# A change to a kernel

A Trainium2 kernel in raw Bass. Each change is traced through the code before it is run; then its result is given, and at the end why.

## The inputs

From the reference program:

~~~python
D_MODEL = 2048
BATCH = 1
SEQ = 256
DEPTH = 1
GRID_W = 64
CTX_LEN = 256
MIX_WIDTH = D_MODEL
DA_HEADS = 8
DA_QK_DIM = 64
DA_V_DIM = 2 * DA_QK_DIM
DA_WIDTH = DA_HEADS * DA_V_DIM
NA_HEADS = 8
NA_HEAD_DIM = 128
NA_WIDTH = NA_HEADS * NA_HEAD_DIM
NA_WIN_ROWS = 8
NA_WIN_COLS = 16
Q_BLOCK = 128
ROPE_BASE = 10000.0
NORM_EPS = 1e-6
SUBLN_EPS = 1e-5
IN_COLS = 4 * DA_WIDTH + 4 * NA_WIDTH
NA_OFF = 4 * DA_WIDTH
CHUNK = 64
D_MIX = D_MODEL
D_CONV = D_MIX // 2
D_MLSTM = D_MIX - D_CONV
CONV_K = 3
M_HEADS = 8
M_HEAD_DIM = D_MLSTM // M_HEADS
D_IN = 3 * D_CONV + 4 * D_MLSTM + 2 * M_HEADS
PEER_HEADS = 8
N_KEYS = 128
N_EXPERTS = N_KEYS * N_KEYS
PEER_TOPK = 16
PEER_QDIM = 256
PEER_HALF = PEER_QDIM // 2
PEER_BLOCK = 128
ALPHA = (2 * DEPTH) ** 0.25
BETA = (8 * DEPTH) ** -0.25
LN_EPS = 1e-5
_drawn_inputs = setup_inputs
def setup_inputs(seed=0):
    out = dict(first_inputs(seed))
    for name, value in second_inputs(seed + 1).items():
        if name != "x":
            out[name + "_2"] = value
    return out
def setup_inputs(seed=0):
    import zlib
    import numpy as np
    out = dict(_drawn_inputs(seed))
    spreads = {}
    factors = {'norm_g': 8.0,
     'b_mod': 3.572,
     'lam_q1': 8.0,
     'lam_k1': 8.0,
     'lam_q2': 3.851,
     'lam_k2': 8.0,
     'subln_g': 8.0,
     'rpb': 8.0,
     'ln_in_b_2': 4.67,
     'conv_b_2': 8.0,
     'mh_norm_g_2': 5.159,
     'ln1_b_2': 5.065,
     'ln2_b_2': 5.616}
    for name, (base, spread) in spreads.items():
        noise = np.random.default_rng([zlib.crc32(name.encode()), seed]).standard_normal(out[name].shape)
        drawn = base * np.exp(spread * noise) if base else spread * noise
        out[name] = __import__('jax').numpy.asarray(drawn.astype(out[name].dtype))
    for name, factor in factors.items():
        out[name] = (out[name] * factor).astype(out[name].dtype)
    return out
~~~

## The kernel

This version passes the check below. Parts that the changes do not touch are left out, as marked.

~~~python
import concourse.bass as bass
from concourse import mybir
from contextlib import ExitStack, contextmanager
T = 256
D = 2048
P = 128
KT = D // P
TT = T // P
WA = 1024
HEADS = 8
SLAB = 1024
LAMBDA_INIT = 0.2
MASKED = -1e30
# ... lines 14 to 20 stand in the diff
C_KEEP, C_ALL = 512, 1224
H_OFFSET = 212960
@contextmanager
def loop(eng, count, step=1):
    with eng.Fori(0, count // step) as i:
        yield i * step if step > 1 else i
def peer_block_kernel(nc, io):
    F, R = mybir.dt.float32, mybir.dt.float32r
# ... lines 29 to 37 left out
    def sem(name):
        used.append(nc.alloc_semaphore(name=name))
        return used[-1]
# ... lines 41 to 51 left out
    with ctx:
# ... lines 53 to 55 left out
        w_hi = [keep(f"w_hi{i}", [P, SLAB], R) for i in range(2)]
        w_lo = [keep(f"w_lo{i}", [P, SLAB], R) for i in range(2)]
        raw_ready = [lasting_sem(f"raw_ready{i}") for i in range(NRAW)]
        hi_ready = lasting_sem("hi_ready")
        lo_ready = lasting_sem("lo_ready")
        multiplied = lasting_sem("multiplied")
        HALVES = [slice(0, SLAB // 2), slice(SLAB // 2, SLAB)]
        def halves(reg, m):
            return 2 * m if reg is None else reg * 2 + 2 * m
        def past(reg, n, scale=1):
            return n if reg is None else (reg if scale == 1 else reg * scale) + n
        def pairs(eng, before, body, items=2 * HEADS):
            before()
            step = 2 * items // HEADS
            with loop(eng, HEADS - 2, 2) as h:
                for e in range(step):
                    body(h, e)
            for e in range(items - step, items):
                body(None, e)
        def wait_multiplied(eng, reg, n):
            eng.wait_ge(multiplied, halves(reg, n) + 4)
# ... lines 77 to 97 left out
        def round_slab(act, reg, m):
            raw_wait(act, (reg, m))
            for x, half in enumerate(HALVES):
                act.wait_ge(multiplied, halves(reg, m) + (x + 1))
                act.activation(w_hi[m % 2][:, half], raw[:, m % NRAW, half], ACT.Copy).then_inc(hi_ready, 1)
        def split_slab(dve, reg, m):
            for x, half in enumerate(HALVES):
                dve.wait_ge(hi_ready, halves(reg, m) + (x + 1))
                dve.tensor_tensor(w_lo[m % 2][:, half], raw[:, m % NRAW, half], w_hi[m % 2][:, half].bitcast(F),
                                  ALU.subtract).then_inc(lo_ready, 1)
        def carry(eng):
            eng.sem_inc(passed, 1)
# ... lines 110 to 113 left out
        def feature_slab(pe, out, reg, m, half, x_hi, x_lo, cols):
            for k in range(8):
                if k % 4 == 0:
                    pe.wait_ge(lo_ready, halves(reg, m) + (k // 4 + 1))
                c = slice(k * P, (k + 1) * P)
                kk = 8 * half + k
                last = mm3(pe, out, (w_hi[m % 2][:, c], w_lo[m % 2][:, c]),
                           (x_hi[:, kk, cols], x_lo[:, kk, cols]), kk == 0, kk == KT - 1)
                if k % 4 == 3:
                    last.then_inc(multiplied, 1)
        def token_slab(pe, outs, reg, m, g, x_hi, x_lo):
            for k in range(2):
                pe.wait_ge(lo_ready, halves(reg, m) + (k + 1))
                c = slice(k * 512, (k + 1) * 512)
                kk = 2 * g + k
                for t, out in enumerate(outs):
                    tok = slice(t * P, (t + 1) * P)
                    last = mm3(pe, out, (x_hi[:, kk, tok], x_lo[:, kk, tok]),
                               (w_hi[m % 2][:, c], w_lo[m % 2][:, c]), kk == 0, kk == KT - 1)
                last.then_inc(multiplied, 1)
        PS = ctx.enter_context(nc.psum_tensor("PS", [P, 8, 512], F))
        cst = keep("cst", [P, C_KEEP])
        ident = cst[:, C_IDENT:C_IDENT + P]
# ... lines 137 to 141 left out
        g_blanked = lasting_sem("g_blanked")
# ... lines 143 to 146 left out
        def bcast(row):
            return bass.AP(row.tensor, row.offset, [[0, P], [1, row.shape[-1]]])
        chains = {}
        def chain(eng, name):
            if name not in chains:
                chains[name] = [sem(name), 0]
            def step(instruction):
                chains[name][1] += 1
                instruction.then_inc(chains[name][0], 1)
                eng.wait_ge(chains[name][0], chains[name][1])
# ... lines 157 to 163 stand in the diff
        src_in2 = lambda n: io["w_in2_s"][n]
        src_out2 = lambda n: io["w_out2_s"][n]
        src_wq = lambda n: io["wq_s"][n]
        src_u = lambda n: io["u_s"][n]
        v_view = io["v"].rearrange("(i j) (a c) -> (j a) i c", j=N_KEYS, a=2)
        src_v = lambda n: v_view[n]
        src_v_end = lambda n: v_view[N_V - 4 + (0, 2, 1, 3)[n - (N_V - 4)]]
# ... lines 171 to 177 stand in the diff
        BANKS = (0, 1, 2, 3)
        def transpose_z(pe, src, b, z_tr, from_act, from_dve):
# ... lines 180 to 186 left out
        def first_products(pe, out, src, m, x_hi, x_lo, z_tr, from_act, from_dve, parted):
            for b in range(5):
                transpose_z(pe, src, b, z_tr, from_act, from_dve)
            for b in range(KT // 2):
                half, k0 = b // 4, 2 * b % 8
                pe.wait_ge(parted, b + 1)
                if k0 % 4 == 0:
                    pe.wait_ge(lo_ready, 2 * (m + half) + (k0 // 4 + 1))
                for k in (k0, k0 + 1):
                    c = slice(k * P, (k + 1) * P)
                    kk = 8 * half + k
                    last = mm3(pe, out, (w_hi[(m + half) % 2][:, c], w_lo[(m + half) % 2][:, c]),
                               (x_hi[:, kk, :], x_lo[:, kk, :]), kk == 0, kk == KT - 1)
                if k0 % 4 == 2:
                    last.then_inc(multiplied, 1)
                if b < 3:
                    transpose_z(pe, src, b + 5, z_tr, from_act, from_dve)
        def affine_act(act, b, y, g, z_tr, parted, from_act):
# ... lines 205 to 207 left out
            for k in range(2):
                kk = 2 * b + k
# ... lines 210 to 212 left out
        def affine_dve(dve, b, y, g, z_tr, parted, from_dve):
# ... lines 214 to 216 left out
            for k in range(2):
                kk = 2 * b + k
# ... lines 219 to 221 left out
        def head_act(act, y, g, x_hi, m, z_tr, from_act, from_dve, head_hi, parted):
            def hi(b):
                act.wait_ge(from_dve if b % 2 else from_act, b // 2 + 1)
                act.activation(x_hi[:, 2 * b:2 * b + 2, :], y[:, b % 4, :, :], ACT.Copy).then_inc(head_hi, 1)
# ... lines 226 to 288 left out
        with ExitStack() as first:
            def buf(name, shape, dt=F, where=first):
                return where.enter_context(nc.sbuf_tensor(name, shape, dt))
# ... lines 292 to 327 left out
                    def _(sp):
                        sp.dma_start(cin[:, :, :], io["c_cols"]).then_inc(c_in, 16)
                        load_slabs(sp, src_mod, 0, 0, NRAW)
                        load_slabs(sp, src_mod, 0, NRAW, N_MOD)
                        load_slabs(sp, src_a, base["a"], 0, NRAW)
                    @blk.gpsimd
                    def _(pool):
                        clear_last_stage(pool)
                        small_load(pool, cst[:, :], io["consts"][:, 0:C_KEEP])
                        small_load(pool, csta[:, :], io["consts"][:, C_KEEP:C_ALL])
                        small_load(pool, bm[:, :], io["mod_cols"])
                        small_load(pool, lamv[:, :, :].rearrange("p a b -> p (a b)"), bcast(io["lam_in"]))
                        with loop(pool, KT) as k:
                            pool.wait_ge(x_round, k + 1)
                            pool.tensor_tensor(x_lo[:, k, :], xT[:, k, :], x_hi[:, k, :].bitcast(F), ALU.subtract)
# ... lines 343 to 438 left out
            def weigh_a(dve, step, g, mean, root):
                part = (1.0 - LAMBDA_INIT) ** 2
# ... lines 441 to 459 left out
            def project(half_name, q_sb, k_sb, v_sb, g_sb, rope, nxt, ph, more_loads):
                n = half_name
                m0 = base[n]
                src = src_a if n == "a" else src_b
                acc_free, copied, permuted, perm_free, mean, root = (
                    sem(f"{x}_{n}") for x in ("acc_free", "copied", "permuted", "perm_free", "mean", "root"))
# ... lines 466 to 468 left out
                else:
                    diag = o_b[:, 0, 0:512].rearrange("p (b c) -> p b c", b=4)
                    diag_made, gate_mm, gate_out = (sem(x) for x in ("diag_made", "gate_mm", "gate_out"))
                with stage() as blk:
                    @blk.sync
                    def _(sp):
                        load_slabs(sp, src, base[n], NRAW, N_WIN_A)
                        load_slabs(sp, nxt[0], nxt[1], 0, NRAW)
                    @blk.gpsimd
                    def _(pool):
                        clear_last_stage(pool)
                        more_loads(pool)
                    @blk.scalar
                    def _(act):
                        act.sem_inc(acc_free, 2)
                        for part, dst, width in ((0, q_sb, T), (1, k_sb, 2 * T)):
                            m1 = m0 + 16 * part
                            with loop(act, HEADS, 2) as j:
                                for u in range(2):
                                    round_slab(act, j * 2, m1 + 2 * u + 1)
                                    round_slab(act, j * 2, m1 + 2 * u + 2)
                                    wait_multiplied(act, j * 2, m1 + 2 * u + 2)
                                    if not rope:
                                        act.activation(dst[:, j + u, :], PS[:, u, 0:width], ACT.Copy).then_inc(acc_free, 1)
                                        continue
                                    act.wait_ge(perm_free, j + (8 * part + u + 1))
                                    if part:
                                        act.activation(dst[:, j + u, T:2 * T], PS[:, u, T:2 * T], ACT.Copy)
                                    act.activation(staged[:, u, :], PS[:, u, 0:T], ACT.Copy).then_inc(acc_free, 1)
                        for part, dst, nt in ((2, v_sb, 4), (3, g_sb, 2)):
# ... lines 499 to 505 stand in the diff
                                        act.activation(ss[:, 0, :, :], ss[:, 1, :, :], ACT.Sqrt).then_inc(root, 1)
                                    gq = (8 * c + g) // 2 - 1
                                    if n == "b" and part == 3 and g % 2 == 0 and 0 <= gq < 2:
                                        act.wait_ge(gate_mm, gq + 1)
                                        act.activation(gate_b[:, gq * 512:(gq + 1) * 512], PS[:, 6 + gq % 2, :], ACT.Copy)\
                                           .then_inc(gate_out, 1)
                                wait_multiplied(act, None, m1 + 8)
# ... lines 513 to 517 left out
                    def _(dve):
                        if rope:
                            dve.sem_inc(perm_free, 2)
                        step = chain(dve, f"dve_{n}")
                        rotated = sem(f"rotated_{n}")
                        for part, dst in ((0, q_sb), (1, k_sb)):
                            m1 = m0 + 16 * part
                            with loop(dve, HEADS, 2) as j:
                                for s in range(4):
                                    split_slab(dve, j * 2, m1 + s + 1)
                                for u in range(2 if rope else 0):
                                    dve.wait_ge(permuted, j + (8 * part + u + 1))
                                    dve.tensor_tensor(roped[:, u, 0, :], staged[:, u, :], cos_t, ALU.mult)
                                    dve.tensor_tensor(roped[:, u, 1, :], PS[:, 2 + u, 0:T], sin_t, ALU.mult).then_inc(rotated, 1)
# ... lines 532 to 538 stand in the diff
                                    mask_bias(dve, g)
                                weigh_a(dve, step, g, mean, root)
                                if 16 <= g < 20 and g % 2 == 0:
                                    gq = (g - 16) // 2
                                    if gq:
                                        dve.wait_ge(gate_mm, gq)
                                    for b in range(4):
                                        i = dve.tensor_scalar(diag[:, b, :], ident, gateT[:, 4 * gq + b:4 * gq + b + 1], None, ALU.mult)
                                    i.then_inc(diag_made, 1)
                    @blk.tensor
                    def _(pe):
                        for part, cols in ((0, slice(0, T)), (1, slice(0, 2 * T))):
                            m1 = m0 + 16 * part
                            with loop(pe, HEADS, 2) as j:
                                for u in range(2):
                                    pe.wait_ge(acc_free, j + (8 * part + u + 1))
                                    for half in range(2):
                                        feature_slab(pe, PS[:, u, cols], j * 2, m1 + 2 * u + half, half, x_hi, x_lo, cols)
                                for u in range(2 if rope else 0):
                                    pe.wait_ge(acc_free, j + (8 * part + u + 3))
                                    pe.matmul(PS[:, 2 + u, 0:T], perm, staged[:, u, :], start=True, stop=True)\
                                      .then_inc(permuted, 1)
                        for part, nt in ((2, 4), (3, 2)):
                            for c in range(2):
                                m1 = m0 + 16 * part + 8 * c
# ... lines 564 to 570 left out
                                for g in range(8):
                                    token_slab(pe, [PS[:, b0 + t, :] for t in range(nt)], None, m1 + g, g, x_hi, x_lo)
                                    if n == "b" and (part, c) == (3, 0) and g % 2 and g < 4:
                                        gq = g // 2
                                        pe.wait_ge(diag_made, gq + 1)
# ... lines 576 to 578 left out
                                        last.then_inc(gate_mm, 1)
            def gate_slab(pe, reg, s, g0, bank, gate_read):
                n, half = s // 2, s % 2
                if half == 0:
                    pe.wait_ge(gate_read, past(reg, n + 1))
                raw_wait(pe, (None if reg is None else reg * 2, g0 + s))
                for j in range(8):
                    last = pe.matmul(PS[:, bank(n), 0:P], raw[:, (g0 + s) % NRAW, j * P:(j + 1) * P],
                                     cc[:, 8 * half + j, :, :].rearrange("p w c -> p (w c)"),
                                     start=(half == 0 and j == 0), stop=(half == 1 and j == 7))
                last.then_inc(lo_ready, 2)
            def gate_column(dve, reg, n, g0, k0, bank, gate_read):
                dve.wait_ge(lo_ready, past(reg, 2 * g0 + 4 * n + 4, 4))
                k = k0 + n
                at = slice(k, k + 1) if reg is None else ds(reg + k, 1)
                dve.tensor_tensor(gateT[:, at], PS[:, bank(n), 0:1],
                                  bm[:, 32 + k:33 + k] if reg is None else bm[:, ds(reg + (32 + k), 1)],
                                  ALU.add).then_inc(gate_read, 1)
            def attend_a(q_sb, k_sb, v_sb, g_sb, ph):
# ... lines 598 to 611 left out
                with stage() as blk:
                    @blk.sync
                    def _(sp):
                        load_slabs(sp, src_gate, base["gate"], NRAW, N_GATE)
                        load_slabs(sp, src_b, base["b"], 0, NRAW)
# ... lines 617 to 645 left out
                        def start():
                            pe.sem_inc(o_out, 2)
                            pe.sem_inc(multiplied, 2 * N_GATE)
                            score(None, 0)
                            score(None, 1)
                            pe.sem_inc(gate_read, 2)
                            gate_slab(pe, None, 0, g0, bank, gate_read)
# ... lines 653 to 672 left out
                    def _(dve):
# ... lines 674 to 690 left out
                        def item(reg, e):
                            if reg is not None or e + 2 < 2 * HEADS:
                                maxima(reg, e + 2)
                            if reg is not None or e + 1 < 2 * HEADS:
                                weigh(reg, e + 1)
                            if e % 2 == 0:
                                gate_column(dve, reg, e // 2, g0, 0, bank, gate_read)
                        def start():
                            maxima(None, 0)
                            maxima(None, 1)
                            weigh(None, 0)
                        pairs(dve, start, item)
                        dve.wait_ge(o_squared, 1 + 2 * HEADS)
                        dve.wait_ge(o_out, 2 + 2 * HEADS)
                        split_slab(dve, None, base["b"])
                    @blk.scalar
                    def _(act):
# ... lines 708 to 714 left out
                        def head_out(reg, e):
                            t = e % 2
                            act.wait_ge(pv, past(reg, e + 1, 2))
                            head = e // 2 * P
                            feats = slice(head, head + P) if reg is None else ds(reg * P + head, P)
                            act.wait_ge(o_squared, past(reg, e + 1, 2))
                            act.activation(junk[:, :], PS[:, 6, 0:P], ACT.Square,
                                           accum_out=ss[:, 0, past(reg, e // 2), t:t + 1]).then_inc(o_squared, 1)
                            act.activation(o_a[:, t, feats], PS[:, 6, 0:P], ACT.Copy).then_inc(o_out, 1)
                        def item(reg, e):
                            t = e % 2
                            if e:
                                head_out(reg, e - 1)
                            act.wait_ge(attnT, past(reg, e + 1, 2))
                            act.activation(atT[:, t, :], PS[:, 4, :], ACT.Copy).then_inc(attnT_sb, 1)
                            if reg is not None or e + 2 < 2 * HEADS:
                                exponentials(reg, e + 2)
                        exponentials(None, 0)
                        exponentials(None, 1)
                        act.sem_inc(o_squared, 1)
# ... lines 735 to 742 left out
                        act.sem_inc(hi_ready, 2 * N_GATE)
                        round_slab(act, None, base["b"])
            def attend_b(q_sb, k_sb, v_sb, g_sb, bias, ph):
                qs = nc.alloc_sbuf_tensor_at("qs_b", [P, 2, T], F, offset=x_at)
                sc, at_, atT = (nc.alloc_sbuf_tensor_at(x, [P, 2, 512], F, offset=x_at + (2 * i + 1) * 2048)
                                for i, x in enumerate(("sc_b", "at_b", "atT_b")))
                sm = buf("sm_b", [P, 2, 4], F, ph)
                names = ("head_in", "scores", "biased", "mx", "exps", "recips", "attnT", "attnT_sb", "pv", "o_out")
# ... lines 751 to 764 stand in the diff
                        def stage_head(reg, n):
                            pool.tensor_copy(qs[:, n % 2, :], q_sb[:, past(reg, n), :]).then_inc(head_in, 1)
                        pool.sem_inc(head_in, 1)
                        stage_head(None, 1)
                        with loop(pool, HEADS - 2, 2) as h:
                            for n in range(2, 4):
                                pool.wait_ge(scores, h * 2 + 2 * (n - 1))
                                stage_head(h, n)
                    @blk.tensor
                    def _(pe):
                        def score(reg, e):
# ... lines 776 to 782 left out
                            pe.matmul(PS[:, t, :], q[:, w, t * P:(t + 1) * P], k_sb[:, past(reg, e // 2), :],
# ... lines 784 to 794 stand in the diff
                            for c in range(4):
                                last = pe.transpose(PS[:, 4 + t, c * P:(c + 1) * P], at_[:, t, c * P:(c + 1) * P], ident)
# ... lines 797 to 804 stand in the diff
                                head = e // 2 * P
                                feats = slice(head, head + P) if reg is None else ds(reg * P + head, P)
                                last = pe.matmul(PS[:, 6 + t, 0:P], atT[:, t, c * P:(c + 1) * P], v_sb[:, c, feats],
# ... lines 808 to 811 left out
                    def _(dve):
# ... lines 813 to 819 left out
                            dve.tensor_reduce(sm[:, t, 0:1], sc[:, t, :], X, ALU.max, negate=True).then_inc(mx, 1)
# ... lines 821 to 836 stand in the diff
                        def exponential(reg, e):
                            t = e % 2
# ... lines 839 to 862 stand in the diff
                    k_sb = buf(f"k_{n}", [P, HEADS, 2 * T], F, ph)
# ... lines 864 to 866 left out
                    if n == "b":
                        bias = buf("bias", [P, TT, HEADS, T], F, ph)
                        bias_in, blank = sem("bias_in"), sem("blank")
                    def more_loads(pool):
                        if n == "b":
# ... lines 872 to 878 left out
                            wait_multiplied(pool, None, base["b"] + 34)
# ... lines 880 to 882 left out
                                pool.dma_start(g_blank[:, c, :], h_buf[:, 1, :]).then_inc(g_blanked, 16)
# ... lines 884 to 890 stand in the diff
                        if n == "a":
# ... lines 892 to 895 left out
            with ExitStack() as ph:
                oc_hi = buf("oc_hi", [P, KT, T], R, ph)
                oc_lo = buf("oc_lo", [P, KT, T], R, ph)
                final_g = buf("final_g_b", [P, D], F, ph)
                xb = buf("xb", [P, TT, D], F, ph)
# ... lines 901 to 908 stand in the diff
                m0 = base["out"]
                with stage() as blk:
                    @blk.sync
                    def _(sp):
                        load_slabs(sp, src_out, base["out"], NRAW, N_OUT)
                        load_slabs(sp, src_in2, base["in2"], 0, NRAW)
# ... lines 915 to 920 stand in the diff
                        pool.wait_ge(g_blanked, 256)
                        pool.memset(msq[:, :, 4:5], 1e-6 * D).then_inc(padded, 1)
                    @blk.tensor
                    def _(pe):
                        both = [o_a, o_b]
                        def turn(b):
# ... lines 927 to 929 left out
                            for k in range(2):
                                for t in range(TT):
                                    kk = 2 * b + k
# ... lines 933 to 938 stand in the diff
                            if c >= 2:
                                pe.wait_ge(gated, c - 1)
                            outs = [PS[:, 4 + 2 * (c % 2) + t, :] for t in range(TT)]
# ... lines 942 to 958 stand in the diff
                            act.wait_ge(tr, b + 1)
                            act.activation(oc_hi[:, 2 * b:2 * b + 2, :], PS[:, b % 4, :].rearrange("p (k t) -> p k t", k=2),
                                           ACT.Copy).then_inc(rnd, 1)
# ... lines 962 to 968 left out
                        def root(t):
# ... lines 970 to 983 stand in the diff
                        square(3, 0, 6)
                        round_slab(act, None, m0 + N_OUT)
                        root(0)
                        act.wait_ge(scaled, 1)
                        z_act(act, h_buf, 0, slice(0, D // 2))
# ... lines 989 to 994 left out
                    def _(dve):
                        step = chain(dve, "dve_out1")
                        def turned(b):
                            dve.wait_ge(rnd, b + 1)
                            s = slice(2 * b, 2 * b + 2)
                            dve.tensor_tensor(oc_lo[:, s, :], PS[:, b % 4, :].rearrange("p (k t) -> p k t", k=2),
                                              oc_hi[:, s, :].bitcast(F), ALU.subtract).then_inc(cp, 1)
# ... lines 1002 to 1004 left out
                        def gate(c, tiles):
# ... lines 1006 to 1015 left out
                        def weigh(c, tiles):
                            cs = slice(c * 512, (c + 1) * 512)
                            for t in tiles:
                                i = dve.tensor_tensor(h_buf[:, t, cs], xb[:, t, cs], final_g[:, cs], ALU.mult)
                            step(i)
                        def gather(c, tiles):
                            for t in tiles:
# ... lines 1023 to 1050 stand in the diff
                                add(c, tiles)
                            if c >= 0 and i % 8 == 3:
# ... lines 1053 to 1055 left out
                        def sums(t):
                            step(dve.bn_aggr(mv[:, t, 0:2], stats[:, t, :, :]))
                            dve.wait_ge(squared, 7 + t)
# ... lines 1059 to 1064 stand in the diff
                        weigh(3, [0])
                        gather(3, [0])
                        sums(0)
                        wait_multiplied(dve, None, m0 + N_OUT)
                        gate(3, [1])
# ... lines 1070 to 1099 left out
        mh_g = buf2("mh_g", [P, WA])
# ... lines 1101 to 1128 left out
        ln_in, h_made, resid, asked, given, scaled_t, first_tile = (
            sem(x + "_4") for x in ("ln_in", "h_made", "resid", "asked", "given", "scaled_t", "first_tile"))
        m0 = base["in2"]
# ... lines 1132 to 1138 left out
            def _(sp):
                load_slabs(sp, src_in2, base["in2"], NRAW, N_WIN2)
                load_slabs(sp, src_out2, base["out2"], 0, NRAW)
                load_slabs(sp, src_out2, base["out2"], NRAW, N_OUT2)
                load_slabs(sp, src_wq, base["wq"], 0, NRAW)
# ... lines 1144 to 1574 left out
        GB = 2
# ... lines 1576 to 1597 left out
        with ExitStack() as ph:
# ... lines 1599 to 1646 left out
            with stage() as blk:
# ... lines 1648 to 1877 left out
                def _(dve):
# ... lines 1879 to 2015 left out
                    def residual(q):
                        dve.wait_ge(multiplied, LAST + 2 * q + 2)
# ... lines 2018 to 2037 left out
                    for t in range(TT):
                        for x, cols in enumerate(OUT_PARTS):
# ... lines 2040 to 2044 left out
                            else:
                                step(dve.scalar_tensor_tensor(hb[:, t, cols], hb[:, t, cols], mv[:, t, 0:1], par[0][:, cols],
                                                              ALU.subtract, ALU.mult))
                            dve.scalar_tensor_tensor(hb[:, t, cols], hb[:, t, cols], mv[:, t, 4:5], par[1][:, cols],
# ... lines 2049 to 2055 stand in the diff
    c = np.zeros((P, C_ALL), np.float32)
    p = np.arange(P)
    c[p, C_IDENT + p] = 1
    c[:, C_ONES:C_ONES + P] = 1
    c[:, C_TRI:C_TRI + P] = np.where(p[:, None] <= p[None, :], 0.0, MASKED)
# ... lines 2061 to 2079 left out
def token_slabs(w):
    import numpy as np
    n = w.shape[1] // 512
    return np.ascontiguousarray(w.reshape(8, 2, P, n, 512).transpose(3, 0, 2, 1, 4)).reshape(8 * n, P, SLAB)
def cols(v):
    return v.reshape(-1, P).T
def lay_out(i):
    import numpy as np
    w_in, w2 = i["w_in"][0], i["w_in_2"][0]
    pad = np.pad(i["rpb"][0], ((0, 0), (0, 0), (48, 48)))
    rpb_e = np.stack([pad[:, :, 63 - j:127 - j] for j in range(64)], axis=1).reshape(HEADS, 64, 15 * 64)
    half = lambda o: np.concatenate([feature_slabs(w_in[:, o:o + 2 * WA]), token_slabs(w_in[:, o + 2 * WA:o + 4 * WA])])
# ... lines 2092 to 2107 stand in the diff
        "w_gate_cols": w2[:, 7 * WA:].reshape(KT, P, 16).transpose(1, 0, 2).reshape(P, KT * 16),
        "b_gate": i["b_gate_2"], "mh_g": i["mh_norm_g_2"],
        "ln_cols": np.concatenate([cols(i[n][0] if i[n].ndim > 1 else i[n])
                                   for n in ("ln_in_g_2", "ln_in_b_2", "ln1_g_2", "ln1_b_2")], axis=1),
# ... lines 2112 to 2117 left out
def kernel(**inputs):
# ... lines 2119 to 2123 left out
    arrays, io = {}, {}
    for name in NAMES:
        a = np.ascontiguousarray(laid[name])
        arrays[f"in_{name}"] = a
        io[name] = nc.dram_tensor(f"in_{name}", a.shape, mybir.dt.from_np(a.dtype), kind="ExternalInput").ap()
    io["out"] = nc.dram_tensor("out_0_dram", (T, D), mybir.dt.float32, kind="ExternalOutput").ap()
# ... lines 2130 to 2132 left out
~~~

## The check

Each version is built for the chip and then run in the instruction-level simulator with its race detector on. The run must end, and the outputs must be finite and agree with the reference within bounds. A version can fail by a data race, a semaphore race, a deadlock, NaN or inf, wrong values, a read of memory that it has not written, or a refusal by the build. The simulator fills memory that was never written with NaN and refuses most reads of bytes that still belong to an earlier tile. The race detector takes semaphore waits and drains, with what follows from them, as order. Queue order serves between TensorE's matmuls and transposes, except in the row-tile case below; on another engine it does not order a compute instruction's write after an earlier compute instruction's read, whatever the distance. It also counts as data races, when nothing orders them, two engines on one PSUM bank and 32-partition quadrant, reads included; two matmuls from different row tiles of one tiling mode into one bank and quadrant; and two Pool instructions in which different Q7 cores both read or both write the same 16 partitions, the cores being counted from each operand's start partition. A wait on an engine's compute instruction covers its earlier compute instructions. Most reads of SBUF or PSUM bytes last written under another tensor's name are refused, padding included.

## Change 1, to the kernel above

~~~diff
--- before.py
+++ after.py
@@ -14,7 +14,7 @@
 ALPHA = 2 ** 0.25
 N_KEYS = 128
 TOPK = 16
-N_MOD, N_WIN_A, N_GATE, N_WIN_B, N_OUT, N_WIN2, N_OUT2, N_WQ, N_U, N_V = 64, 64, 16, 64, 32, 112, 32, 32, 256, 256
+N_MOD, N_WIN_A, N_GATE, N_WIN_B, N_OUT, N_WIN2, N_OUT2, N_WQ, N_U, N_V = 64, 64, 16, 64, 48, 112, 32, 32, 256, 256
 NRAW = 4
 C_IDENT, C_ONES, C_TRI, C_IOTA = 0, 128, 256, 384
 C_PERM, C_COS, C_SIN, C_NAMASK, C_EYE8 = 512, 640, 896, 1152, 1216
@@ -157,7 +157,6 @@
             return step
         src_mod = lambda n: io["w_mod_s"][n]
         src_gate = lambda n: io["w_gate_s"][n]
-        src_gate_b = lambda n: io["w_gate_s"][n + N_GATE]
         src_a = lambda n: io["w_in_a"][n]
         src_b = lambda n: io["w_in_b"][n]
         src_out = lambda n: io["w_out_s"][n]
@@ -171,7 +170,7 @@
         OUT_PARTS = [slice(0, 1024), slice(1024, 1536), slice(1536, 2048)]
         base = {}
         at = 0
-        for name, n in (("mod", N_MOD), ("a", N_WIN_A), ("gate", N_GATE), ("b", N_WIN_B), ("gate_b", N_GATE), ("out", N_OUT), ("in2", N_WIN2),
+        for name, n in (("mod", N_MOD), ("a", N_WIN_A), ("gate", N_GATE), ("b", N_WIN_B), ("out", N_OUT), ("in2", N_WIN2),
                         ("out2", N_OUT2), ("wq", N_WQ), ("u", N_U), ("v", N_V)):
             base[name] = at
             at += n
@@ -499,7 +498,7 @@
                             for c in range(2):
                                 m1 = m0 + 16 * part + 8 * c
                                 for g in range(8):
-                                    if m1 + g + 1 < m0 + N_WIN_A:
+                                    if n == "b" or m1 + g + 1 < m0 + N_WIN_A:
                                         round_slab(act, None, m1 + g + 1)
                                     if n == "b" and (part, c, g) == (2, 0, 2):
                                         act.wait_ge(mean, 1)
@@ -532,7 +531,7 @@
                                     dve.wait_ge(rotated, j + (8 * part + u + 1))
                                     dve.tensor_tensor(dst[:, j + u, 0:T], roped[:, u, 0, :], roped[:, u, 1, :], ALU.add)\
                                        .then_inc(perm_free, 1)
-                        for g in range(31):
+                        for g in range(32 if n == "b" else 31):
                             split_slab(dve, None, m0 + 32 + g + 1)
                             if n == "b":
                                 if g < 2 * HEADS:
@@ -751,14 +750,7 @@
                 head_in, scores, biased, mx, exps, recips, attnT, attnT_sb, pv, o_out = (
                     sem("b_" + x) for x in names)
                 scale = float(P) ** -0.5
-                g0 = base["gate_b"]
-                gate_read = sem("b_gate_read")
-                bank = lambda n: 2 + n % 2
                 with stage() as blk:
-                    @blk.sync
-                    def _(sp):
-                        load_slabs(sp, src_gate_b, base["gate_b"], NRAW, N_GATE)
-                        load_slabs(sp, src_out, base["out"], 0, NRAW)
                     @blk.gpsimd
                     def _(pool):
                         clear_last_stage(pool)
@@ -784,11 +776,8 @@
                                       start=True, stop=True).then_inc(scores, 1)
                         def start():
                             pe.sem_inc(o_out, 2)
-                            pe.sem_inc(multiplied, 2 * N_GATE)
                             score(None, 0)
                             score(None, 1)
-                            pe.sem_inc(gate_read, 2)
-                            gate_slab(pe, None, 0, g0, bank, gate_read)
                         def item(reg, e):
                             t = e % 2
                             pe.wait_ge(exps, past(reg, e + 1, 2))
@@ -797,8 +786,6 @@
                             last.then_inc(attnT, 1)
                             if reg is not None or e + 2 < 2 * HEADS:
                                 score(reg, e + 2)
-                            if reg is not None or e + 1 < 2 * HEADS:
-                                gate_slab(pe, reg, e + 1, g0, bank, gate_read)
                             pe.wait_ge(attnT_sb, past(reg, e + 1, 2))
                             pe.wait_ge(o_out, past(reg, e + 1, 2))
                             for c in range(4):
@@ -821,16 +808,14 @@
                         def item(reg, e):
                             t = e % 2
                             dve.wait_ge(exps, past(reg, e + 1, 2))
+                            dve.wait_ge(o_out, past(reg, e + 1, 2))
                             dve.reciprocal(sm[:, t, 2:3], sm[:, t, 1:2]).then_inc(recips, 1)
                             if reg is not None or e + 2 < 2 * HEADS:
                                 add_bias(reg, e + 2)
-                            if e % 2 == 0:
-                                gate_column(dve, reg, e // 2, g0, HEADS, bank, gate_read)
                         def start():
                             add_bias(None, 0)
                             add_bias(None, 1)
                         pairs(dve, start, item)
-                        split_slab(dve, None, base["out"])
                     @blk.scalar
                     def _(act):
                         act.preload_act_table(ACT.Exp)
@@ -839,24 +824,31 @@
                             act.wait_ge(mx, past(reg, e + 1, 2))
                             act.activation(at_[:, t, :], sc[:, t, :], ACT.Exp, bias=sm[:, t, 0:1],
                                            accum_out=sm[:, t, 1:2]).then_inc(exps, 1)
-                        def item(reg, e):
+                        def head_out(reg, e):
                             t = e % 2
-                            act.wait_ge(attnT, past(reg, e + 1, 2))
-                            act.activation(atT[:, t, :], PS[:, 4 + t, :], ACT.Copy).then_inc(attnT_sb, 1)
                             act.wait_ge(pv, past(reg, e + 1, 2))
                             act.wait_ge(recips, past(reg, e + 1, 2))
                             head = e // 2 * P
                             feats = slice(head, head + P) if reg is None else ds(reg * P + head, P)
                             act.activation(o_b[:, t, feats], PS[:, 6 + t, 0:P], ACT.Copy,
                                            scale=sm[:, t, 2:3]).then_inc(o_out, 1)
-                            if reg is not None or e + 2 < 2 * HEADS:
-                                exponential(reg, e + 2)
-                        def start():
-                            exponential(None, 0)
-                            exponential(None, 1)
-                        pairs(act, start, item)
-                        act.sem_inc(hi_ready, 2 * N_GATE)
-                        round_slab(act, None, base["out"])
+                        def item(reg, e):
+                            t = e % 2
+                            act.wait_ge(attnT, past(reg, e + 1, 2))
+                            act.activation(atT[:, t, :], PS[:, 4 + t, :], ACT.Copy).then_inc(attnT_sb, 1)
+                            if e:
+                                head_out(reg, e - 1)
+                            if reg is not None or e + 1 < 2 * HEADS:
+                                exponential(reg, e + 1)
+                        exponential(None, 0)
+                        for e in range(2):
+                            item(None, e)
+                        with loop(act, HEADS - 2, 2) as h:
+                            for e in range(2, 6):
+                                item(h, e)
+                        for e in range(2 * HEADS - 2, 2 * HEADS):
+                            item(None, e)
+                        head_out(None, 2 * HEADS - 1)
             for n in ("a", "b"):
                 with ExitStack() as ph:
                     q_sb = buf(f"q_{n}", [P, HEADS, T], F, ph)
@@ -884,7 +876,7 @@
                     g_late = g_sb
                     if n == "b":
                         gate_b = buf("gate_b", [P, D], F, ph)
-                    nxt = (src_gate, base["gate"]) if n == "a" else (src_gate_b, base["gate_b"])
+                    nxt = (src_gate, base["gate"]) if n == "a" else (src_out, base["out"])
                     with ExitStack() as ph2:
                         project(n, q_sb, k_sb, v_sb, g_sb, n == "a", nxt, ph2, more_loads)
                     with ExitStack() as ph2:
@@ -901,8 +893,16 @@
                 tmp = buf("tmp1", [P, TT, 512], F, ph)
                 junk = buf("junk1", [P, 512], F, ph)
                 msq = buf("msq", [P, TT, 5], F, ph)
-                diag = buf("diag1", [P, 4, P], F, ph)
-                diag_made, gate_mm, gate_out = (sem(x + "_1") for x in ("diag_made", "gate_mm", "gate_out"))
+                gc_hi = buf("gc_hi", [P, KT], R, ph)
+                gc_lo = buf("gc_lo", [P, KT], R, ph)
+                gc_rows = buf("gc_rows", [P, KT, 2, P // 2], R, ph)
+                choose = buf("choose", [P, P], F, ph)
+                gate_row = [buf(f"gate_row{i}", [P, 512], F, ph) for i in range(2)]
+                chosen, rows_made, row_out, gate_mm, gate_out = (
+                    sem(x + "_1") for x in ("chosen", "rows_made", "row_out", "gate_mm", "gate_out"))
+                def place(i):
+                    return i if i < 8 else 2 * i - 8 if i < 24 else i + 16
+                out_at = {place(i): i for i in range(32)}
                 tr, rnd, cp, ob_gated, xin, gated, resid, squared, asked, given, weighted, scaled, first_tile, padded = (
                     sem(x + "_1") for x in ("tr", "rnd", "cp", "ob_gated", "xin", "gated", "resid",
                                             "squared", "asked", "given", "weighted", "scaled", "first_tile", "padded"))
@@ -915,6 +915,12 @@
                     @blk.gpsimd
                     def _(pool):
                         clear_last_stage(pool)
+                        pool.memset(choose[:, :], 0.0).then_inc(chosen, 1)
+                        pool.wait_ge(chosen, 1)
+                        for r in (0, P // 2):
+                            pool.memset(choose[r:r + 1, :], 1.0).then_inc(chosen, 1)
+                        pool.wait_ge(chosen, 3)
+                        pool.dma_start(gate_b[:, D // 2:D], bcast(io["gate_bias"])).then_inc(xin, 16)
                         pool.dma_start(xb[:, :, :], x_tok).then_inc(xin, 16)
                         pool.dma_start(final_g[:, :], bcast(io["final_g"])).then_inc(xin, 16)
                         pool.dma_start(lnc[:, :, :].rearrange("p a b -> p (a b)"), io["ln_cols"]).then_inc(xin, 16)
@@ -933,6 +939,18 @@
                                     src = both[kk // 8][:, t, (kk % 8) * P:(kk % 8 + 1) * P]
                                     last = pe.transpose(PS[:, b % 4, (2 * k + t) * P:(2 * k + t + 1) * P], src, ident)
                             last.then_inc(tr, 1)
+                        def gate_slab(q, g, m):
+                            if q == 0 and g == 0:
+                                pe.wait_ge(rows_made, 1)
+                                pe.wait_ge(chosen, 3)
+                            for k in range(2):
+                                pe.wait_ge(lo_ready, halves(None, m) + (k + 1))
+                                c = slice(k * 512, (k + 1) * 512)
+                                kk = 2 * g + k
+                                rows = gc_rows[:, kk, :, :].rearrange("p a c -> p (a c)")
+                                pe.matmul(PS[:, 2 + q, :], rows, w_hi[m % 2][:, c], start=(kk == 0), stop=False)
+                                pe.matmul(PS[:, 2 + q, :], rows, w_lo[m % 2][:, c], start=False, stop=(kk == KT - 1))\
+                                  .then_inc(multiplied, 1)
                         for b in range(4):
                             turn(b)
                         for c in range(4):
@@ -942,17 +960,16 @@
                             for g in range(8 if c < 3 else 6):
                                 if c == 0:
                                     pe.wait_ge(cp, g + 1)
-                                token_slab(pe, outs, None, m0 + 8 * c + g, g, oc_hi, oc_lo)
+                                token_slab(pe, outs, None, m0 + place(8 * c + g), g, oc_hi, oc_lo)
                                 if c == 0 and g < 4:
                                     turn(g + 4)
-                                if c == 1 and g in (1, 3):
-                                    gq = g // 2
-                                    pe.wait_ge(diag_made, gq + 1)
-                                    for b in range(4):
-                                        last = pe.matmul(PS[:, gq, b * P:(b + 1) * P], cst[:, C_ONES:C_ONES + P], diag[:, b, :],
-                                                         start=True, stop=True)
-                                    last.then_inc(gate_mm, 1)
-                        last_pair(pe, outs, m0 + 30, oc_hi, oc_lo, first_tile)
+                                if c in (1, 2):
+                                    gate_slab(c - 1, g, m0 + place(8 * c + g) + 1)
+                                if c in (2, 3) and g == 2:
+                                    pe.wait_ge(row_out, c - 1)
+                                    pe.matmul(PS[:, c - 2, :], choose[:, :], gate_row[c - 2][:, :], start=True, stop=True)\
+                                      .then_inc(gate_mm, 1)
+                        last_pair(pe, outs, m0 + place(30), oc_hi, oc_lo, first_tile)
                     @blk.scalar
                     def _(act):
                         def turned(b):
@@ -970,14 +987,17 @@
                             act.wait_ge(asked, t + 1)
                             act.activation(mv[:, t, 3:4], mv[:, t, 2:3], ACT.Sqrt).then_inc(given, 1)
                         act.preload_act_table(ACT.Sqrt)
-                        for i in range(N_OUT - 1):
-                            round_slab(act, None, m0 + i + 1)
+                        for n in range(N_OUT - 1):
+                            round_slab(act, None, m0 + n + 1)
+                            if n in (place(16), place(24)):
+                                q = (n - place(16)) // 16
+                                wait_multiplied(act, None, m0 + n)
+                                act.activation(gate_row[q][:, :], PS[:, 2 + q, :], ACT.Copy).then_inc(row_out, 1)
+                            if n not in out_at:
+                                continue
+                            i = out_at[n]
                             if i < 4:
                                 turned(i + 4)
-                            if i in (10, 13):
-                                gq = (i - 10) // 3
-                                act.wait_ge(gate_mm, gq + 1)
-                                act.activation(gate_b[:, (gq + 2) * 512:(gq + 3) * 512], PS[:, gq, :], ACT.Copy).then_inc(gate_out, 1)
                             if i >= 8 and i % 8 == 4:
                                 for t in range(TT):
                                     square(i // 8 - 1, t, 2 * (i // 8 - 1))
@@ -1023,28 +1043,38 @@
                                 i = dve.bn_stats(stats[:, t, c, :], h_buf[:, t, c * 512:(c + 1) * 512])
                             step(i)
                         tiles = range(TT)
-                        for i in range(N_OUT - 1):
-                            split_slab(dve, None, m0 + i + 1)
+                        for n in range(N_OUT - 1):
+                            split_slab(dve, None, m0 + n + 1)
+                            if n not in out_at:
+                                continue
+                            i = out_at[n]
                             if i == 0:
                                 turned(2)
                                 turned(3)
                             if i < 4:
                                 turned(i + 4)
+                            if i == 4:
+                                step(dve.tensor_copy(gc_hi[:, :], csilu[:, :, 0]))
+                                step(dve.tensor_tensor(gc_lo[:, :], csilu[:, :, 0], gc_hi[:, :].bitcast(F), ALU.subtract))
+                            if i in (5, 6):
+                                part = (gc_hi, gc_lo)[i - 5]
+                                x = dve.tensor_copy(gc_rows[:, :, i - 5, :],
+                                                    part[:, :].bitcast(F)[:, :, None].broadcast_to([P, KT, P // 2]))
+                                if i == 6:
+                                    x.then_inc(rows_made, 1)
                             if i == 7:
-                                dve.wait_ge(xin, 48)
+                                dve.wait_ge(xin, 64)
                                 dve.wait_ge(padded, 1)
-                            if i in (5, 11):
-                                gq = (i - 5) // 6
-                                if gq:
-                                    dve.wait_ge(gate_mm, gq)
-                                for b in range(4):
-                                    x = dve.tensor_scalar(diag[:, b, :], ident, gateT[:, 8 + 4 * gq + b:9 + 4 * gq + b], None, ALU.mult)
-                                x.then_inc(diag_made, 1)
-                            if i == 16:
-                                dve.wait_ge(gate_out, 2)
+                            if i in (20, 28):
+                                q = (i - 20) // 8
+                                dve.wait_ge(gate_mm, q + 1)
+                                late_gate = gate_b[:, (q + 2) * 512:(q + 3) * 512]
+                                dve.tensor_tensor(late_gate, late_gate, PS[:, q, :], ALU.add).then_inc(gate_out, 1)
                             c = i // 8 - 1
                             if c >= 0 and i % 8 == 1:
-                                wait_multiplied(dve, None, m0 + 8 * c + 8)
+                                if c == 2:
+                                    dve.wait_ge(gate_out, 1)
+                                wait_multiplied(dve, None, m0 + place(8 * c + 7) + 1)
                                 gate(c, tiles)
                                 dve.sem_inc(gated, 1)
                             if c >= 0 and i % 8 == 2:
@@ -1059,6 +1089,7 @@
                             step(dve.tensor_reduce(mv[:, t, 5:6], msq[:, t, :], X, ALU.add))
                             dve.scalar_tensor_tensor(mv[:, t, 2:3], mv[:, t, 5:6], 1e-5 / D, mv[:, t, 1:2], ALU.mult, ALU.add)\
                                .then_inc(asked, 1)
+                        dve.wait_ge(gate_out, 2)
                         dve.wait_ge(first_tile, 1)
                         gate(3, [0])
                         add(3, [0])
@@ -2049,7 +2080,7 @@
                                                      ALU.mult, ALU.add).then_inc(ready, 1)
         top.close()
 NAMES = ["x", "ctx", "c_cols", "consts", "mod_cols", "lam_in", "w_mod_s", "w_gate_s", "w_in_a", "w_in_b", "rpb_e", "subln_g",
-         "w_out_s", "final_g", "ln_in_g", "ln_in_b", "w_in2_s", "conv_cols", "w_gate_cols", "b_gate", "mh_g", "w_out2_s",
+         "w_out_s", "gate_bias", "final_g", "ln_in_g", "ln_in_b", "w_in2_s", "conv_cols", "w_gate_cols", "b_gate", "mh_g", "w_out2_s",
          "ln_cols", "ln1_g", "ln1_b", "wq_s", "keys", "u_s", "v", "ln2_g", "ln2_b"]
 def constants():
     import numpy as np
@@ -2092,16 +2123,18 @@
     mod = feature_slabs(i["w_mod"][0]).reshape(3, KT, 2, P, SLAB).transpose(1, 0, 2, 3, 4)
     out2 = token_slabs(i["w_out_2"][0]).reshape(4, 8, P, SLAB)
     conv = feature_slabs(w2[:, 0:3 * WA]).reshape(3, 8, 2, P, SLAB).transpose(1, 0, 2, 3, 4).reshape(48, P, SLAB)
+    out1, gate_late = token_slabs(i["w_out"][0]), token_slabs(i["w_mod"][0][:, 2 * D + D // 2:3 * D])
+    with_gate = np.stack([out1[8:24], gate_late], axis=1).reshape(32, P, SLAB)
     return {
         "x": i["x"][0], "ctx": i["ctx"][0],
         "c_cols": np.stack([cols(i["c"][0]), cols(i["c_ctx"])], axis=2),
         "consts": constants(),
         "mod_cols": np.concatenate([cols(i["b_mod"][0]), cols(i["norm_g"][0])], axis=1),
         "lam_in": np.concatenate([i["lam_q1"][0], i["lam_k1"][0], i["lam_q2"][0], i["lam_k2"][0]])[None],
-        "w_mod_s": mod[:, 0:2].reshape(N_MOD, P, SLAB), "w_gate_s": mod[:, 2].reshape(2 * N_GATE, P, SLAB),
+        "w_mod_s": mod[:, 0:2].reshape(N_MOD, P, SLAB), "w_gate_s": mod[0:KT // 2, 2].reshape(N_GATE, P, SLAB),
         "w_in_a": half(0), "w_in_b": half(4 * WA),
         "rpb_e": rpb_e, "subln_g": i["subln_g"],
-        "w_out_s": token_slabs(i["w_out"][0]),
+        "w_out_s": np.concatenate([out1[0:8], with_gate, out1[24:32]]), "gate_bias": i["b_mod"][0][None, 2 * D + D // 2:3 * D],
         "final_g": i["final_g"][None], "ln_in_g": i["ln_in_g_2"][None], "ln_in_b": i["ln_in_b_2"][None],
         "w_in2_s": np.concatenate([feature_slabs(w2[:, 3 * WA:5 * WA]), token_slabs(w2[:, 5 * WA:7 * WA]), conv]),
         "conv_cols": np.concatenate([cols(i["conv_w_2"][0, n]) for n in range(3)] + [cols(i["conv_b_2"][0])], axis=1),
~~~

### Trace

1. Hunks in order.
- `N_OUT` goes from 32 to 48.
- `src_gate_b` and `base["gate_b"]` go.
- In `project`, half b now rounds and splits one more slab (act drops the bound, dve runs `range(32)`).
- In `attend_b`, the sync block, the gate slabs, `gate_column` and the trailing `round_slab`/`split_slab` go. DVE gains a wait on `o_out`, and act is reordered around `head_out`.
- `nxt` for b becomes `src_out`.
- The out stage drops `diag1` and adds `gc_hi`, `gc_lo`, `gc_rows`, `choose`, `gate_row0/1`, three semaphores (`chosen`, `rows_made`, `row_out`) and `place`/`out_at`.
- Pool gains three memsets and one DMA into `gate_b`.
- PE gains `gate_slab` into banks 2 and 3, and a `choose` matmul into banks 0 and 1.
- act copies rows out; dve builds `gc_rows` and adds the gate; waits are renumbered.
- The host interleaves `w_out_s`, halves `w_gate_s` and adds `gate_bias`.

2. Slab numbering. Before: out = 64+64+16+64+16 = 224 and in2 = 256. After: out = 208 and in2 = 208+48 = 256. 208 is a multiple of 4 and of 2, so `m % NRAW` and `m % 2` keep phase, and later stages see unchanged counts.

3. Hand-over from project b. Is slab 208 rounded and split once? act at part 3, c=1, g=7 has m1+g+1 = m0+64 = 208. dve at g=31 splits m0+32+32 = 208. `load_slabs(sp, nxt[0], nxt[1], 0, NRAW)` brings it. The out stage starts at `m0 + n + 1` = 209. `attend_b` no longer adds 2*N_GATE to `multiplied` or `hi_ready`, nor does it own slabs, so the totals match. `weigh_a(dve, step, 31, ...)` is a new call whose body is left out.

4. `attend_b` on act. The order is exp 0; items 0 and 1; the loop with h = 0, 2, 4 and e = 2..5, giving 2h+e = 2..5, 6..9, 10..13; then 14 and 15; then head_out 15. All sixteen are covered. `head_out(h, 1)` at e=2 uses head 0 + h*P, which is item 2h+1.

5. Does this order deadlock? Act item e waits attnT e+1, for which PE needs exps e+1, issued in act item e-1. Head_out e-1 needs pv e (PE item e-1: attnT_sb e, and o_out e, meaning outputs through e-3) and recips e (DVE item e-1: exps e, o_out e). Those come from act items up to e-1. Exp e+1 needs mx e+2, from `add_bias(e+1)` in DVE item e-1, whose score comes from PE item e-1. No cycle: item 0 has o_out = 2 from `pe.sem_inc(o_out, 2)`.

6. Overwrites in that order.
- `sm[:, t, 2:3]` of e is written after `dve.wait_ge(o_out, e+1)`, which is head_out(e-2) done: the added wait closes it.
- exp e+1 writes `at_` and `sm[..1]` after head_out(e-1) waited for pv and recips of e-1, so both readers are past.
- `atT[:, t]` at e is written after item e-1 waited for pv e-1, covering item e-2.
- PE rewrites PS bank 4+t after it waited for attnT_sb e-1 in item e-2.
- Bank 6+t is guarded by o_out.
- Act's increments of `o_out` follow PE's initial 2 through pv, so no different increments meet the new wait.

7. `place`. i = 0..7 maps to 0..7; 8..23 to 8, 10, ..., 38; 24..31 to 40..47. The host stacks out1[8:24] on even and gate_late on odd positions 8..39. `token_slabs` of a [2048, 1024] matrix gives 2*8 = 16 slabs, q = 0 first. PE runs position 8+2g, then 9+2g, and at c=2 24+2g, then 25+2g. `last_pair` begins at 46. Each gate slab increments `multiplied` twice, once per half after its `w_lo` product, so reuse of `w_hi`/`w_lo` stays in step.

8. The gate product. `gc_rows` gives stationary columns 0..63 = hi and 64..127 = lo, so PSUM row 0 is hi·w and row 64 is lo·w. `choose` has ones on rows 0 and 64 only, so the fp32 matmul places their sum on every partition. `start` is on the first product at kk=0 and `stop` on the last at kk=15; the Trainium skill on PSUM has the first matmul clear the bank's bits, and banks 2 and 3 hold one group each. Operands are float32r pairs or plain fp32 pairs. The bias slice and weight columns both begin at 2D + D/2, and `csilu[:, :, 0]` matches `c` stacked first in `c_cols`.

9. PSUM banks. Are banks 0..3 free of the transposes? At c=0, PE waits `cp` up to 8, and `cp` follows `rnd`, so both readers are done before c=1. Products of c use banks 4..7. Act reads bank 2 at n = place(16) = 24 after `wait_multiplied(m0 + 24)`, which includes gate slab 23. PE then writes bank 3. At n=40 the wait covers slab 39. PE never writes bank 2 again in this stage's printed lines.

10. `row_out` and `gate_mm`. PE at c=2, g=2 has passed slab 29 and waits row_out 1; act gives it at n=24 with no later dependency. DVE waits gate_mm 1 at i=20, n=32. The second: row_out 2 at n=40, PE after slab 42, DVE at i=28, n=44. For gated: PE at c=2 needs 1, from i=9 (n=10); at c=3 it needs 2, from i=17 (n=26). All forward. Dve waits for slabs below 8, 23 and 39 at i = 9, 17, 25, which include each group's last output slab.

11. Gate consumer order. c=2 gates at i=25 after `gate_out` 1 from i=20. c=3 gates after the loop and `gate_out` 2. The in-place add follows `xin` 64: DMAs for gate_b, xb, final_g and lnc give 4*16. Its inputs are one SBUF and one PSUM tensor, legal on VectorE.

12. Chains on dve. `gc_hi` and `gc_lo` go through `step`, so the i=5 and i=6 copies read settled data; `rows_made` on the second copy covers the first. Pool waits `chosen` 1 before rewriting rows 0 and 64, so the Q7 warning about different cores is met. Those two rows do not share a 16-partition group. PE waits `chosen` 3.

13. Memory. Out-stage growth is 64+64+8192+512+4096-2048 = 10,880 bytes. `gate_b` is entered in the b-phase `ph` and used after it, as are perhaps others; lines 864-866 and 892-895, which would fix the layout, are left out. The allocation and life of `csilu` are left out too. Neither a total nor an overlap can be formed.

14. Weighing. Counts, banks and host layout agree. The riskiest new access is the reciprocal's rewrite of `sm[:, t, 2:3]` beside the deferred head_out, closed by `dve.wait_ge(o_out, past(reg, e + 1, 2))`. The remaining doubt lies in unseen placement of `gate_b` and `csilu`. The forecast is a pass.

Verdict before the run: it passes the check (chance of passing: 71 in 100).

### Result

The version passed the check. It also gave the right result on a Trainium2 chip.

## Why change 1 passed

A near version failed with a data race:

~~~text
RaceCondition: Serialization hazard (Pool instruction with Q7 core 0 writing SBUF partitions 64-79 then Pool instruction with Q7 core 4 writing SBUF partitions 64-79): the earlier instruction is Pool instruction #86 and engine Pool is only synchronized with Pool instructions through #84 when the current instruction issues; two Q7 cores both reading, or both writing, the same 16 SBUF partitions at the same time can corrupt data and hang the Pool engine (seen on trn2 hardware). Make the Pool engine wait for the earlier instruction's completion before it issues the current one.
Earlier instruction:
[cut]
~~~

From that version to this one:

~~~diff
--- before.py
+++ after.py
@@ -920,4 +920,5 @@
                         for r in (0, P // 2):
                             pool.memset(choose[r:r + 1, :], 1.0).then_inc(chosen, 1)
+                        pool.wait_ge(chosen, 3)
                         pool.dma_start(gate_b[:, D // 2:D], bcast(io["gate_bias"])).then_inc(xin, 16)
                         pool.dma_start(xb[:, :, :], x_tok).then_inc(xin, 16)
~~~

The weak place is Pool's start in the out stage. The second pass of `for r in (0, P // 2)` runs `pool.memset(choose[r:r + 1, :], 1.0)` with start partition 64, so Q7 core 0 writes in the group 64-79. A later Pool compute instruction starting at partition 0 gives that group to core 4. The printed one is `pool.memset(msq[:, :, 4:5], 1e-6 * D)`. Before it stand DMA issues and `pool.wait_ge(g_blanked, 256)`, which waits for blanking DMAs, not for the row memset.

This version has `pool.wait_ge(chosen, 3)` straight after the loop. The count is 1 for the full memset plus 2 for the rows, so row 64 is finished before anything follows.

The near version lacks exactly that line. Its message has core 0, then core 4, writing 64-79, with Pool synchronised only through #84 and the earlier instruction #86. That fits #84 as the full memset, ordered by `pool.wait_ge(chosen, 1)`, and #86 as the row-64 memset. The later instruction is cut from the message; it is likely the `msq` memset. The deciding rule comes from the message and the check: cores count from the operand's start partition. The Trainium skill's GPSIMD page adds that consecutive Pool instructions are no barrier between cores.

The trace in hindsight. The forecast was right, but the decisive Pool pair was not closed. Step 12 is false where it says "Pool waits `chosen` 1 before rewriting rows 0 and 64, so the Q7 warning about different cores is met": that wait orders only the full memset before the row memsets. Row 64 against the later `msq` memset needs `chosen` at 3 on Pool, and the step credits the wait for 3 to PE alone. The near version kept both the wait for 1 and PE's wait, and still raced.

The recounted slab positions, base 208, `xin` 64 and growth of 10,880 bytes hold. Steps 5 and 6 soundly close the reordered attention. Step 3 left the `weigh_a` body open, and step 13 the placement and life of `gate_b` and `csilu`; the pass settles these for the check.

To carry over. When a change adds Pool compute instructions on operands starting at a nonzero partition, map the cores from each start and follow Pool to its next compute instruction, past DMA issues and unrelated waits. Require a Pool wait on the last added instruction or a later Pool compute instruction, an explicit Pool drain, or an order on Pool that follows from other waits and drains, where different cores both read or both write the same 16 partitions.
